# A change to a kernel

A Trainium2 kernel in Tile. Each change is traced through the code before it is run; then its result is given, and at the end why.

## The inputs

From the reference program:

~~~python
D_MODEL = 1024
BATCH = 1
SEQ = 256
DEPTH = 2
GRID_W = 64
CTX_LEN = 256
EPS = 1e-6
DIFF_HEADS = 6
DIFF_DH = 64
DIFF_QK = DIFF_HEADS * 2 * DIFF_DH
DIFF_V = DIFF_HEADS * 2 * DIFF_DH
FOURIER_GROUPS = 4
FOURIER_GC = 64
FOURIER_W = FOURIER_GROUPS * FOURIER_GC
EVEN_IN = 2 * DIFF_QK + DIFF_V + FOURIER_W
EVEN_MIX = DIFF_V + FOURIER_W
Q_BLOCK = 128
ROPE_BASE = 10000.0
ROPE_PAIRS = DIFF_DH // 4
CHUNK = 128
SGU_GROUPS = 8
SGU_GC = 128
SGU_W = SGU_GROUPS * SGU_GC
ODD_IN = 2 * SGU_W
PEER_HEADS = 8
N_KEYS = 128
N_EXPERTS = N_KEYS * N_KEYS
PEER_TOPK = 16
PEER_DQ = 256
PEER_HALF = PEER_DQ // 2
PEER_BLOCK = 128
N_EVEN = (DEPTH + 1) // 2
N_ODD = DEPTH // 2
kernel_name = 'hybrid_diffattn_fourier_sgu_peer_dit'
_drawn_inputs = setup_inputs
def setup_inputs(seed: int = 0) -> dict:
    key = jax.random.key(seed)
    ks = jax.random.split(key, 24)
    D = D_MODEL
    def nrm(k, shape, s):
        return jax.random.normal(k, shape, jnp.float32) * s
    return {
        'x': nrm(ks[0], (BATCH, SEQ, D), 1.0),
        'c': nrm(ks[1], (BATCH, D), 1.0),
        'ctx': nrm(ks[2], (BATCH, CTX_LEN, D), 1.0),
        'c_ctx': nrm(ks[3], (D,), 1.0),
        'ada_w': nrm(ks[4], (DEPTH, D, 6 * D), 0.5 * D ** -0.5),
        'ada_b': nrm(ks[5], (DEPTH, 6 * D), 0.02),
        'norm1_g': 1.0 + nrm(ks[6], (DEPTH, D), 0.02),
        'norm2_g': 1.0 + nrm(ks[7], (DEPTH, D), 0.02),
        'final_g': 1.0 + nrm(ks[8], (D,), 0.02),
        'even_w_in': nrm(ks[9], (N_EVEN, D, EVEN_IN), D ** -0.5),
        'even_w_out': nrm(ks[10], (N_EVEN, EVEN_MIX, D), EVEN_MIX ** -0.5),
        'diff_lambda': nrm(ks[11], (N_EVEN, 4, DIFF_DH), 0.1),
        'diff_norm_g': 1.0 + nrm(ks[12], (N_EVEN, 2 * DIFF_DH), 0.02),
        'odd_w_in': nrm(ks[13], (N_ODD, D, ODD_IN), D ** -0.5),
        'odd_b_in': nrm(ks[14], (N_ODD, ODD_IN), 0.02),
        'sgu_norm_g': 1.0 + nrm(ks[15], (N_ODD, SGU_W), 0.02),
        'sgu_w': nrm(ks[16], (N_ODD, SGU_GROUPS, CHUNK, CHUNK), 0.5 * CHUNK ** -0.5),
        'sgu_b': 1.0 + nrm(ks[17], (N_ODD, SGU_GROUPS, CHUNK), 0.02),
        'odd_w_out': nrm(ks[18], (N_ODD, SGU_W, D), SGU_W ** -0.5),
        'peer_wq': nrm(ks[19], (DEPTH, D, PEER_HEADS * PEER_DQ), D ** -0.5),
        'peer_keys': nrm(ks[20], (DEPTH, PEER_HEADS, 2, N_KEYS, PEER_HALF), PEER_HALF ** -0.5),
        'peer_u': nrm(ks[21], (DEPTH, N_EXPERTS, D), D ** -0.5),
        'peer_v': nrm(ks[22], (DEPTH, N_EXPERTS, D), 0.5),
    }
def setup_inputs(seed=0):
    import zlib
    import numpy as np
    out = dict(_drawn_inputs(seed))
    spreads = {}
    factors = {'norm1_g': 4.394,
     'norm2_g': 9.095,
     'final_g': 9.051,
     'diff_norm_g': 6.034,
     'odd_b_in': 7.672,
     'sgu_norm_g': 50.073,
     'sgu_b': 26.782}
    for name, (base, spread) in spreads.items():
        noise = np.random.default_rng([zlib.crc32(name.encode()), seed]).standard_normal(out[name].shape)
        drawn = base * np.exp(spread * noise) if base else spread * noise
        out[name] = jnp.asarray(drawn.astype(out[name].dtype))
    for name, factor in factors.items():
        out[name] = (out[name] * factor).astype(out[name].dtype)
    return out
~~~

## The kernel

This version passes the check below. Parts that the changes do not touch are left out, as marked.

~~~python
import math
from contextlib import ExitStack
import numpy as np
import concourse.bass as bass
import concourse.tile as tile
from concourse import mybir
from concourse._compat import with_exitstack
F32 = mybir.dt.float32
F32R = mybir.dt.float32r
F16 = mybir.dt.float16
I32 = mybir.dt.int32
U32 = mybir.dt.uint32
AF = mybir.ActivationFunctionType
OP = mybir.AluOpType
AX = mybir.AxisListType
PSUM = bass.MemoryType.PSUM
P = 128
D = 1024
KT = 8
T = 256
EPS = 1e-6
NEG = -3.0e38
LAM_INIT = 0.8 - 0.6 * math.exp(0.0)
C_NORM = 0
C_ADAB = C_NORM + 5 * 8
C_HEADG = C_ADAB + 2 * 48
C_BU = C_HEADG + 1
C_SGUG = C_BU + 8
C_END = C_SGUG + 8
K_ID = 0
K_ONES = K_ID + 128
K_PERM = K_ONES + 128
K_COS = K_PERM + 128
K_SIN = K_COS + 256
K_DFT = K_SIN + 256
K_CH = K_DFT + 1024
K_IOTA = K_CH + 256
K_END = K_IOTA + 128
RAW_BUFS = 4
HL_BUFS = 3
AHEAD = 2
POOL_KT = 5
TB = 4
GSCALE = 16384.0
class Stream:
    def __init__(self, nc, raw_pool, hl_pool):
        self.nc = nc
        self.raw_pool, self.hl_pool = raw_pool, hl_pool
        self.specs = []
        self.raw = {}
        self.hl = {}
        self.loaded = 0
        self.freed = 0
        self.gone = set()
        self.next_split = 0
        self.pos = 0
        self.pool_kt = POOL_KT
    def add(self, src, n, kind):
        for i in range(n):
            self.specs.append((src[i], kind))
    def load(self):
        while self.loaded < len(self.specs) and self.loaded < self.freed + RAW_BUFS:
            t = self.raw_pool.tile([P, 1024], F32, name="raw")
            self.nc.sync.dma_start(t, self.specs[self.loaded][0])
            self.raw[self.loaded] = t
            self.loaded += 1
    def _free(self, n):
        self.gone.add(n)
        while self.freed in self.gone:
            self.gone.remove(self.freed)
            self.freed += 1
        self.load()
    def _split(self, n):
        nc = self.nc
        raw = self.raw.pop(n)
        hi = self.hl_pool.tile([P, KT, P], F32R, name="whi")
        lo = self.hl_pool.tile([P, KT, P], F32R, name="wlo")
# ... lines 78 to 86 left out
    def ahead(self):
        self.load()
        while self.next_split < len(self.specs) and len(self.hl) < AHEAD:
            n = self.next_split
            if n >= self.loaded:
                return
            self.next_split += 1
            if self.specs[n][1] == "split":
                self._split(n)
    def next(self):
        n = self.pos
        assert self.specs[n][1] == "split"
        if n not in self.hl:
            self.ahead()
        self.pos += 1
        return self.hl.pop(n)
    def next_raw(self):
        n = self.pos
        assert self.specs[n][1] == "raw"
        self.load()
        self.pos += 1
        return n, self.raw.pop(n)
@with_exitstack
def trunk(ctx, tc, a, out):
    nc = tc.nc
    ctx.enter_context(tc.manual_schedule())
    stat = ctx.enter_context(tc.tile_pool(name="stat", bufs=1))
    raws = ctx.enter_context(tc.tile_pool(name="raws", bufs=RAW_BUFS))
    hls = ctx.enter_context(tc.tile_pool(name="hls", bufs=HL_BUFS))
    ps = ctx.enter_context(tc.tile_pool(name="ps", bufs=2, space=PSUM))
    V, A_, G = nc.vector, nc.scalar, nc.gpsimd
    def mmb():
        return ps.tile([P, 512], F32, name="mm", bufs=2)
    def gb():
        return ps.tile([P, 512], F32, name="gg", bufs=2)
    def accb():
        return ps.tile([P, 512], F32, name="acc", bufs=4)
    S = Stream(nc, raws, hls)
    S.add(a["ada0h"], 16, "split")
    S.add(a["w_in_v"], 6, "split")
    for h in range(6):
        S.add(a["w_in_k"][h:h + 1], 1, "split")
        S.add(a["ada0t"][5 * h:5 * h + 3], 3, "raw")
        S.add(a["w_in_q"][h:h + 1], 1, "split")
        S.add(a["ada0t"][5 * h + 3:5 * h + 5], 2, "raw")
    S.add(a["w_in_f"], 2, "split")
    S.add(a["ada0t"][30:32], 2, "raw")
    S.add(a["w_out0"], 8, "split")
    def peer_specs(l):
        for i in range(2):
            S.add(a[f"wq{l}"][8 * i:8 * i + 8], 8, "split")
            S.add(a[f"keys{l}"][i:i + 1], 1, "raw")
        S.add(a[f"eu{l}"], 128, "split")
        for i in range(128):
            S.add(a[f"ev{l}"][i:i + 1], 1, "split")
            if l == 0 and i % 2 == 1 and i // 2 < 48:
                S.add(a["ada1t"][i // 2:i // 2 + 1], 1, "raw")
# ... lines 144 to 149 left out
    cT = stat.tile([P, KT, 2], F32, name="cT")
    A_.dma_start(cT, a["cT"])
    cols = stat.tile([P, C_END], F32, name="cols")
    x = stat.tile([P, KT, T], F32, name="x")
    ident = stat.tile([P, P], F32, name="ident")
    ones = stat.tile([P, P], F32, name="ones")
    rep = stat.tile([P, P, TB], F16, name="rep")
    eps = stat.tile([P, 1], F32, name="eps")
# ... lines 158 to 160 left out
    mod = stat.tile([P, 2, 48], F32, name="mod")
    sc1 = stat.tile([P, 8], F32, name="sc1")
    thi = stat.tile([P, KT, T], F32R, name="thi")
    tlo = stat.tile([P, KT, T], F32R, name="tlo")
    def ncol(i, n=1):
        return cols[:, i:i + n]
    cs = stat.tile([P, KT, 2], F32, name="cs")
    A_.activation(cs, cT, AF.Silu)
    def mm3(o, whi, wlo, xhi, xlo, start, stop):
        nc.tensor.matmul(o, lhsT=whi, rhs=xhi, start=start, stop=False)
        nc.tensor.matmul(o, lhsT=whi, rhs=xlo, start=False, stop=False)
        nc.tensor.matmul(o, lhsT=wlo, rhs=xhi, start=False, stop=stop)
    def lin(o, unit, xhi, xlo, order=range(KT)):
        whi, wlo = unit
        for j, k in enumerate(order):
            mm3(o, whi[:, k, :], wlo[:, k, :], xhi[:, k, :], xlo[:, k, :], j == 0, j == KT - 1)
    def wide(outs, units, acts):
        for half, get in enumerate(units):
            whi, wlo = get()
            for i, (o, (th, tl)) in enumerate(zip(outs, acts)):
                for k in range(4):
                    kk = half * 4 + k
                    wh = whi[:, 2 * k:2 * k + 2, :].rearrange("p a c -> p (a c)")
                    wl = wlo[:, 2 * k:2 * k + 2, :].rearrange("p a c -> p (a c)")
                    nc.tensor.matmul(o, lhsT=th[:, kk, :], rhs=wh, start=kk == 0 and i % 2 == 0, stop=False,
                                     skip_group_check=True)
                    nc.tensor.matmul(o, lhsT=th[:, kk, :], rhs=wl, start=False, stop=False,
                                     skip_group_check=True)
                    nc.tensor.matmul(o, lhsT=tl[:, kk, :], rhs=wh, start=False, stop=kk == 7 and i % 2 == 1,
                                     skip_group_check=True)
    class Norm:
        def __init__(self, pool, src):
            self.pool, self.src, self.late, self.n = pool, src, [], 0
            self.p = gb()
        def feed(self, k, lag=0):
            sq = self.pool.tile([P, T], F32, name="sq", bufs=3)
            A_.activation(sq, self.src[:, k, :], AF.Square)
            self.late.append(sq)
            self.drain(lag)
        def drain(self, lag=0):
            while len(self.late) > lag:
                nc.tensor.matmul(self.p[:, :T], lhsT=ones, rhs=self.late.pop(0), start=self.n == 0,
                                 stop=self.n == KT - 1)
                self.n += 1
        def rstd(self):
            self.drain()
            r = self.pool.tile([P, T], F32, name="rr", bufs=1)
            A_.activation(r, self.p[:, :T], AF.Sqrt, bias=eps, scale=1.0 / D)
            q = self.pool.tile([P, T], F32, name="rq", bufs=1)
            V.reciprocal(q, r)
            return q
        def apply(self, scale, shift, hi, lo):
            r = self.rstd()
            for k in range(KT):
                t = self.pool.tile([P, T], F32, name="nt", bufs=3)
                e = G if k % 3 == 2 else V
                e.tensor_tensor(t, self.src[:, k, :], r, op=OP.mult)
                h = self.pool.tile([P, T], F32, name="nh", bufs=2)
                V.tensor_scalar(h, t, scale[:, k:k + 1], shift[:, k:k + 1], op0=OP.mult, op1=OP.add)
                A_.activation(hi[:, k, :], h, AF.Copy)
                V.tensor_tensor(lo[:, k, :], h, hi[:, k, :].bitcast(F32), op=OP.subtract)
    def mod_scale(o, sc, g):
        V.scalar_tensor_tensor(o, sc, 1.0, g, op0=OP.add, op1=OP.mult)
    def split_to(hi, lo, src):
        A_.activation(hi, src, AF.Copy)
        V.tensor_tensor(lo, src, hi.bitcast(F32), op=OP.subtract)
    def residual(nrm, d, p, gate):
        V.scalar_tensor_tensor(x[:, d, :], p, gate, x[:, d, :], op0=OP.mult, op1=OP.add)
        nrm.feed(d, lag=2)
    with ExitStack() as mx:
        hst = ExitStack()
        hp = hst.enter_context(tc.tile_pool(name="m0h", bufs=1, side="right"))
        chi = hp.tile([P, KT, T], F32R, name="chi")
        clo = hp.tile([P, KT, T], F32R, name="clo")
        big = mx.enter_context(tc.tile_pool(name="m0", bufs=1))
        cst = big.tile([P, K_END], F32, name="cst")
        vt = big.tile([P, 4, 768], F32, name="vt")
        ft = big.tile([P, 2, 256], F32, name="ft")
        acc = [big.tile([P, 1024], F32, name=f"acca{i}") for i in range(2)]
        mhi = big.tile([P, KT, T], F32R, name="mhi")
        mlo = big.tile([P, KT, T], F32R, name="mlo")
        lamb = big.tile([P, 256], F32, name="lamb")
        with tc.tile_pool(name="m0n", bufs=2) as npl:
            xc = npl.tile([P, KT, T], F32, name="xc", bufs=1)
# ... lines 245 to 248 left out
            csr = npl.tile([P, KT, 4], F32R, name="csr", bufs=1)
            A_.activation(csr[:, :, 0:2], cs, AF.Copy)
            V.tensor_tensor(csr[:, :, 2:4], cs, csr[:, :, 0:2].bitcast(F32), op=OP.subtract)
            nc0, nx0 = Norm(npl, xc), Norm(npl, x)
            pa = [accb() for _ in range(4)]
            for i in range(16):
# ... lines 255 to 262 left out
                (nc0 if i < 8 else nx0).feed(k)
            ar = npl.tile([4, 2048], F32, name="ar", bufs=1)
# ... lines 265 to 273 left out
            modc = npl.tile([P, 2, 16], F32, name="modc", bufs=1)
            sc1c = npl.tile([P, 8], F32, name="sc1c", bufs=1)
# ... lines 276 to 280 left out
            nc0.apply(sc1c, modc[:, 0, 0:8], chi, clo)
            nx0.apply(sc1, mod[:, 0, 0:8], thi, tlo)
        tmp = mx.enter_context(tc.tile_pool(name="m0t", bufs=2))
        A_.dma_start(cst, a["consts"])
        A_.dma_start(lamb, a["lam"].to_broadcast([P, 256]))
        na = [0]
        def ada0(n):
            for _ in range(n):
                i = na[0]
                v, k = divmod(i, KT)
                ac = acc[v % 2]
                m, u = S.next_raw()
                if k == 0:
                    V.tensor_scalar(ac, u, cs[:, k, 0:1], None, op0=OP.mult)
                else:
                    V.scalar_tensor_tensor(ac, u, cs[:, k, 0:1], ac, op0=OP.mult, op1=OP.add)
                S._free(m)
                na[0] += 1
        def ada_cols(ac, layer, vec, c0, n):
            p = gb()
            for c in range(n):
                nc.tensor.matmul(p[:, c:c + 1], lhsT=ac[:, c * P:(c + 1) * P], rhs=ones[:, 0:1],
                                 start=True, stop=True)
            o = vec * 8 + c0
            V.tensor_tensor(mod[:, layer, o:o + n], p[:, :n], ncol(C_ADAB + layer * 48 + o, n), op=OP.add)
        acts = ([(chi[:, :, i * P:(i + 1) * P], clo[:, :, i * P:(i + 1) * P]) for i in range(2)]
                + [(thi[:, :, i * P:(i + 1) * P], tlo[:, :, i * P:(i + 1) * P]) for i in range(2)])
        def unit():
            u = S.next()
            S.ahead()
            return u
        for c in range(3):
            banks = [accb() for _ in range(2)]
            wide([banks[i // 2][:, (i % 2) * 256:(i % 2) * 256 + 256] for i in range(4)], [unit, unit], acts)
            for i in range(4):
# ... lines 316 to 318 left out
        lw = big.tile([P, 4], F32, name="lw")
        lt = big.tile([P, 64], F32, name="lt")
# ... lines 321 to 328 left out
        def rope_a(src_ps):
            s = tmp.tile([P, T], F32, name="rs")
            A_.activation(s, src_ps, AF.Copy)
            return s
        def rope_b(s, dst):
            p = gb()
            nc.tensor.matmul(p[:, :T], lhsT=cst[:, K_PERM:K_PERM + P], rhs=s, start=True, stop=True)
            m = tmp.tile([P, T], F32, name="rm")
            V.tensor_tensor(m, p[:, :T], cst[:, K_SIN:K_SIN + T], op=OP.mult)
            c = tmp.tile([P, T], F32, name="rc")
            G.tensor_tensor(c, s, cst[:, K_COS:K_COS + T], op=OP.mult)
            V.tensor_tensor(dst, m, c, op=OP.add)
        def scores(qh, kh, qt):
            E, z = [], []
            for m in range(2):
# ... lines 344 to 346 left out
                mx8 = tmp.tile([P, 8], F32, name="mx8", bufs=4)
                V.tensor_reduce(mx8[:, 0:1], p, axis=AX.X, op=OP.max)
                V.tensor_scalar(mx8[:, 1:2], mx8[:, 0:1], -0.125, None, op0=OP.mult)
                e = tmp.tile([P, 512], F32, name="e", bufs=4)
# ... lines 351 to 355 left out
            e2 = tmp.tile([P, 512], F32, name="e2", bufs=1)
            V.tensor_scalar(e2, E[1], z[1][:, 4:5], None, op0=OP.mult)
            aa = tmp.tile([P, 512], F32, name="aa", bufs=2)
            V.scalar_tensor_tensor(aa, E[0], z[0][:, 3:4], e2, op0=OP.mult, op1=OP.add)
            return aa
        def attend(h, aas):
            aT = tmp.tile([P, 4, T], F32, name="aT", bufs=1)
# ... lines 363 to 371 left out
            o = tmp.tile([P, T], F32, name="oo")
            A_.activation(o, p[:, :T], AF.Copy)
            sq = tmp.tile([P, T], F32, name="osq")
            A_.activation(sq, p[:, :T], AF.Square)
            return h, o, sq
        def head_norm(h, o, sq):
            pn = gb()
            nc.tensor.matmul(pn[:, :T], lhsT=ones, rhs=sq, start=True, stop=True)
            r = tmp.tile([P, T], F32, name="orr", bufs=1)
            A_.activation(r, pn[:, :T], AF.Sqrt, bias=eps, scale=1.0 / 128)
            q = tmp.tile([P, T], F32, name="orq", bufs=1)
            V.reciprocal(q, r)
            o2 = tmp.tile([P, T], F32, name="oo2", bufs=1)
            V.tensor_tensor(o2, o, q, op=OP.mult)
            o3 = tmp.tile([P, T], F32, name="oo3", bufs=1)
            V.tensor_scalar(o3, o2, ncol(C_HEADG), 1.0 - LAM_INIT, op0=OP.mult, op1=OP.mult)
            split_to(mhi[:, h, :], mlo[:, h, :], o3)
        st = {}
        def heads(h):
            if 0 <= h - 1 < 6:
                qh, kh = st.pop(("qk", h - 1))
                st["a", h - 1] = [scores(qh, kh, qt) for qt in range(2)]
            if ("o", h - 3) in st:
                head_norm(*st.pop(("o", h - 3)))
            if 0 <= h - 2 < 6:
                st["o", h - 2] = attend(h - 2, st.pop(("a", h - 2)))
        for h in range(6):
            kh = tmp.tile([P, 2 * T], F32, name="kh")
            qh = tmp.tile([P, T], F32, name="qh")
            p = mmb()
            u = S.next()
            ada0(3)
            S.ahead()
# ... lines 405 to 409 left out
            u = S.next()
            ada0(2)
            S.ahead()
# ... lines 413 to 417 left out
            if h in (1, 3, 5):
                v = h // 2
                ada_cols(acc[v % 2], 0, 2 + v, 0, 8)
# ... lines 421 to 426 left out
        ada0(2)
        heads(7)
        ada_cols(acc[1], 0, 5, 0, 8)
        fx = []
        for ct in range(2):
# ... lines 432 to 436 left out
            f = tmp.tile([P, 512], F32, name="fx")
# ... lines 438 to 440 left out
        for ct in range(2):
# ... lines 442 to 445 left out
            y = tmp.tile([P, T], F32, name="oo3", bufs=1)
            A_.activation(y, p2[:, :T], AF.Copy)
            split_to(mhi[:, 6 + ct, :], mlo[:, 6 + ct, :], y)
        nrm = Norm(tmp, x)
# ... lines 450 to 455 left out
        mod_scale(sc1, mod[:, 0, 32:40], ncol(C_NORM + 16, 8))
        nrm.apply(sc1, mod[:, 0, 24:32], thi, tlo)
    def peer(layer):
        with ExitStack() as px:
            sm = px.enter_context(tc.tile_pool(name="sm", bufs=1))
            wsp = px.enter_context(tc.tile_pool(name="wsp", bufs=2))
            i1T = sm.tile([P, T], F16, name="i1T")
            i2T = sm.tile([P, T], F16, name="i2T")
            gT = [sm.tile([P, T], F16, name=f"gT{i}") for i in range(2)]
            A = [px.enter_context(tc.tile_pool(name="A0", bufs=1)).tile([P, 64, T], F32, name="A0"), None]
            rt = ExitStack()
            rp = rt.enter_context(tc.tile_pool(name="rp", bufs=1))
            sc = rp.tile([P, 2, 16, P], F32, name="sc")
            with tc.tile_pool(name="rq", bufs=2) as rq:
                for half in range(2):
                    qp = rq.tile([P, 8, T], F32, name="qp", bufs=1)
# ... lines 472 to 491 left out
            def routing():
                Vv_ = rp.tile([P, 2, 16, 16], F32, name="V")
                I = rp.tile([P, 2, 16, 16], U32, name="I")
                If = rp.tile([P, 2, 16, 16], F32, name="If")
                cand = rp.tile([P, 8, 112], F32, name="cand")
                CV = rp.tile([P, 2, 8, 16], F32, name="CV")
                CI = rp.tile([P, 8, 16], U32, name="CI")
                ab = [rp.tile([P, 8, 16], I32, name=f"ab{i}") for i in range(4)]
                af = [rp.tile([P, 8, 16], F32, name=f"af{i}") for i in range(4)]
                sel = rp.tile([P, 8, 16], F32, name="sel")
                i16 = rp.tile([P, 16], F32, name="i16")
                V.tensor_copy(i16, rep[:, :16, 0])
                oh = rp.tile([P, 4, 16, 16], F32, name="oh")
                pick = [rp.tile([P, 2, 8, 16], F32, name=f"pick{i}") for i in range(2)]
                gt = rp.tile([P, 2, 8, 16], F32, name="gt")
                gs = rp.tile([P, 2, 8], F32, name="gs")
                gi = rp.tile([P, 2, 8], F32, name="gi")
                yield
                for tt in range(2):
                    for l in range(16):
                        s = sc[:, tt, l, :]
                        v, i = Vv_[:, tt, l], I[:, tt, l]
                        s2 = rp.tile([P, P], F32, name="s2", bufs=2)
# ... lines 515 to 530 left out
                    for h in range(8):
                        s = cand[:, h, :]
                        s2 = rp.tile([P, P], F32, name="s2", bufs=2)
# ... lines 534 to 584 left out
            def gphase(hf):
                late = None
                for b in range(T // 8):
                    pg = gb()
                    for q in range(8 // TB):
                        t0 = b * 8 + q * TB
                        o2 = wsp.tile([P, P, TB], F16, name="o2")
                        o1 = wsp.tile([P, 64, TB], F16, name="o1", bufs=1)
                        og = [wsp.tile([P, 64, TB], F16, name=f"og{j}") for j in range(2)]
                        V.tensor_tensor(o2, rep, i2T[:, None, t0:t0 + TB].to_broadcast([P, P, TB]),
                                        op=OP.is_equal)
                        V.tensor_tensor(o1, rep[:, hf * 64:hf * 64 + 64],
                                        i1T[:, None, t0:t0 + TB].to_broadcast([P, 64, TB]), op=OP.is_equal)
                        for j in range(2):
                            V.tensor_tensor(og[j], o1, gT[j][:, None, t0:t0 + TB].to_broadcast([P, 64, TB]),
                                            op=OP.mult)
                        if late:
                            late()
                        late = mult_in(hf, pg, o2, og, b, q)
                        yield
                late()
                yield
            def mult_in(hf, pg, o2, og, b, q):
                def f():
                    for t in range(TB):
                        for j in range(2):
                            nc.tensor.matmul(pg[:, (q * TB + t) * 64:(q * TB + t + 1) * 64],
                                             lhsT=o2[:, :, t], rhs=og[j][:, :, t], start=j == 0, stop=j == 1)
                    if q == 8 // TB - 1:
                        av = A[hf][:, :, b * 8:b * 8 + 8].rearrange("p i t -> p t i")
                        V.scalar_tensor_tensor(av, pg.rearrange("p (t i) -> p t i", i=64), 1.0 / GSCALE, av,
                                               op0=OP.mult, op1=OP.mult)
                return f
            def run(gen, n):
                for _ in range(n):
                    if next(gen, "end") == "end":
                        return True
                return False
# ... lines 623 to 625 left out
            for i in range(128):
                if i == 64:
# ... lines 628 to 631 left out
                    A[1] = px.enter_context(tc.tile_pool(name="A1", bufs=1)).tile([P, 64, T], F32, name="A1")
# ... lines 633 to 637 left out
                run(r, 2) if i < 64 else run(g0, 1)
# ... lines 639 to 642 left out
            na = 0
            pacc = None
            due = []
            def wsplit(i):
                split_to(thi[:, i % 4, :], tlo[:, i % 4, :], A[i // 64][:, i % 64, :])
            wsplit(0)
            for i in range(128):
# ... lines 650 to 665 left out
                if layer == 0 and i % 2 == 1 and i // 2 < 48:
                    if na % 8 == 0:
                        pacc = [mmb(), mmb()]
                    m, u = S.next_raw()
                    kt = na % 8
                    for hh in range(2):
                        uu = u[:, hh * 512:(hh + 1) * 512]
                        if kt == 0:
                            V.tensor_scalar(pacc[hh], uu, cs[:, kt, 0:1], None, op0=OP.mult)
                        else:
                            V.scalar_tensor_tensor(pacc[hh], uu, cs[:, kt, 0:1], pacc[hh],
                                                   op0=OP.mult, op1=OP.add)
                    S._free(m)
                    S.ahead()
                    if kt == 7:
                        am = wsp.tile([P, 1024], F32, name="am", bufs=1)
                        for hh in range(2):
                            A_.activation(am[:, hh * 512:(hh + 1) * 512], pacc[hh], AF.Copy)
                        due = [(am, na // 8, hh) for hh in range(4)]
                    na += 1
                elif due:
                    am, vec, hh = due.pop(0)
                    ada_cols(am[:, hh * 256:], 1, vec, 2 * hh, 2)
                if i < 62:
                    run(g1, 1 if i % 32 else 2)
            return [(y[d // 2][:, (d % 2) * T:(d % 2) * T + T], mod[:, layer, 40 + d:41 + d]) for d in range(8)]
    yg = peer(0)
    with ExitStack() as mx:
        big = mx.enter_context(tc.tile_pool(name="m1", bufs=1))
        tmp = mx.enter_context(tc.tile_pool(name="m1t", bufs=2))
        nrm = Norm(tmp, x)
        mod_scale(sc1, mod[:, 1, 8:16], ncol(C_NORM + 8, 8))
        for d, (p, g) in enumerate(yg):
            residual(nrm, d, p, g)
        nrm.apply(sc1, mod[:, 1, 0:8], thi, tlo)
        bvb = big.tile([P, 1024], F32, name="bvb")
        A_.dma_start(bvb, a["bv"].to_broadcast([P, 1024]))
        bsb = big.tile([P, 8, P], F32, name="bsb")
        A_.dma_start(bsb.rearrange("p g c -> p (g c)"), a["bs"].to_broadcast([P, 1024]))
        ut = big.tile([P, 8, T], F32, name="ut")
        vv = big.tile([P, 2, 1024], F32, name="vv")
        vn = big.tile([P, 2, 1024], F32, name="vn")
        st1 = big.tile([P, 16], F32, name="st1")
        for c in range(4):
            bank = accb()
            wide([bank[:, i * 256:i * 256 + 256] for i in range(2)], [unit, unit], acts[2:])
            for tt in range(2):
                z = tmp.tile([P, 256], F32, name="z")
# ... lines 714 to 726 left out
        mhi = big.tile([P, KT, T], F32R, name="m1hi")
        mlo = big.tile([P, KT, T], F32R, name="m1lo")
        for g in range(8):
# ... lines 730 to 733 left out
            s = tmp.tile([P, 2, P], F32, name="s")
# ... lines 735 to 737 left out
            mm = tmp.tile([P, T], F32, name="m")
# ... lines 739 to 742 left out
        nrm = Norm(tmp, x)
# ... lines 744 to 747 left out
        mod_scale(sc1, mod[:, 1, 32:40], ncol(C_NORM + 24, 8))
        nrm.apply(sc1, mod[:, 1, 24:32], thi, tlo)
    yg = peer(1)
    with tc.tile_pool(name="fin", bufs=2) as fin:
        nrm = Norm(fin, x)
# ... lines 753 to 755 left out
        o = fin.tile([P, KT, T], F32, name="fo", bufs=1)
# ... lines 757 to 761 left out
def _shape_constants():
    c = np.zeros((P, K_END), np.float32)
    c[:, K_ID:K_ID + P] = np.eye(P)
    c[:, K_ONES:K_ONES + P] = 1.0
    perm = np.zeros((P, P))
    for m in range(2):
        for i in range(64):
            q, r = divmod(i, 16)
            s = m * 64 + (q ^ 1) * 16 + r
            perm[s, m * 64 + i] = -1.0 if q % 2 == 0 else 1.0
    c[:, K_PERM:K_PERM + P] = perm
    rows = T // 64
    rr = np.repeat(np.arange(rows, dtype=np.float32), 64)
    cc = np.tile(np.arange(64, dtype=np.float32), rows)
    inv = (np.float32(10000.0) ** (-np.arange(16, dtype=np.float32) / np.float32(16))).astype(np.float32)
    ar = (rr[:, None] * inv).astype(np.float32)
    ac = (cc[:, None] * inv).astype(np.float32)
    ang = np.concatenate([ar, ar, ac, ac], axis=-1).astype(np.float64)
    c[:, K_COS:K_COS + T] = np.tile(np.cos(ang).T, (2, 1))
    c[:, K_SIN:K_SIN + T] = np.tile(np.sin(ang).T, (2, 1))
    j = np.arange(T)
    th = 2 * np.pi * ((j[:, None] * j[None, :]) % T) / T
    cs = np.concatenate([np.cos(th), np.sin(th)], axis=1) / 128.0
    c[:, K_DFT:K_DFT + 512] = cs[:P]
    c[:, K_DFT + 512:K_DFT + 1024] = cs[P:]
    j = np.arange(64)
    th = 2 * np.pi * ((j[:, None] * j[None, :]) % 64) / 64
    for g in range(2):
        c[g * 64:(g + 1) * 64, K_CH + g * 64:K_CH + (g + 1) * 64] = np.cos(th)
        c[g * 64:(g + 1) * 64, K_CH + P + g * 64:K_CH + P + (g + 1) * 64] = -np.sin(th)
    c[:, K_IOTA:K_IOTA + P] = np.arange(P)
    return c
def _units(w):
    n = w.shape[1] // P
    return np.ascontiguousarray(w.reshape(KT, P, n, P).transpose(2, 1, 0, 3)).reshape(n, P, 1024)
def _wide(w):
    n = w.shape[1] // 256
    return np.ascontiguousarray(w.reshape(2, 4, P, n, 256).transpose(3, 0, 2, 1, 4)).reshape(2 * n, P, 1024)
def _long(w):
    n = w.shape[1] // 1024
    return np.ascontiguousarray(w.reshape(KT, P, n, 1024).transpose(2, 0, 1, 3)).reshape(KT * n, P, 1024)
def _cols(v):
    return np.asarray(v).reshape(-1, P).T
def _layout(i):
    f = {k: np.asarray(v) for k, v in i.items()}
    a = {}
    a["xT"] = _cols_tokens(f["x"][0])
    a["ctxT"] = _cols_tokens(f["ctx"][0])
    a["cT"] = np.ascontiguousarray(np.stack([_cols(f["c"][0]), _cols(f["c_ctx"])], axis=-1))
    a["cols"] = np.ascontiguousarray(np.concatenate(
        [_cols(f["norm1_g"][0]), _cols(f["norm1_g"][1]), _cols(f["norm2_g"][0]), _cols(f["norm2_g"][1]),
         _cols(f["final_g"]), _cols(f["ada_b"][0]), _cols(f["ada_b"][1]), _cols(f["diff_norm_g"][0]),
         _cols(f["odd_b_in"][0, :1024]), _cols(f["sgu_norm_g"][0])], axis=1))
    a["consts"] = _shape_constants()
    a["lam"] = np.ascontiguousarray(f["diff_lambda"].reshape(1, 256))
    a["ada0h"] = _long(f["ada_w"][0][:, :2048])
    a["ada0t"] = _long(f["ada_w"][0][:, 2048:])
    a["ada1t"] = _long(f["ada_w"][1])
    w = f["even_w_in"][0]
    a["w_in_q"] = _units(w[:, :768])
    a["w_in_k"] = _units(w[:, 768:1536])
    a["w_in_v"] = _wide(w[:, 1536:2304])
    a["w_in_f"] = _wide(w[:, 2304:])
    a["w_out0"] = _units(f["even_w_out"][0])
    a["o_in_u"] = _units(f["odd_w_in"][0][:, :1024])
    a["o_in_v"] = _wide(f["odd_w_in"][0][:, 1024:])
    a["bv"] = np.ascontiguousarray(f["odd_b_in"][:, 1024:])
    a["bs"] = np.ascontiguousarray(f["sgu_b"].reshape(1, 1024))
    a["sgu_wT"] = np.ascontiguousarray(f["sgu_w"][0].transpose(2, 0, 1)).reshape(1, P, 1024)
    a["w_out1"] = _units(f["odd_w_out"][0])
    for l in range(2):
        a[f"wq{l}"] = _units(f["peer_wq"][l])
        k = f["peer_keys"][l].reshape(2, 8, P, P)
        a[f"keys{l}"] = np.ascontiguousarray(k.transpose(0, 3, 1, 2)).reshape(2, P, 1024)
        e = f["peer_u"][l].reshape(P, P, KT, P)
        a[f"eu{l}"] = np.ascontiguousarray(e.transpose(0, 3, 2, 1)).reshape(P, P, 1024)
        a[f"ev{l}"] = np.ascontiguousarray(f["peer_v"][l]).reshape(P, P, 1024)
    return a
def _cols_tokens(t):
    return np.ascontiguousarray(t.reshape(T, KT, P).transpose(2, 1, 0))
def kernel(**inputs):
# ... lines 843 to 847 left out
    for n, v in arrays.items():
        aps[n] = nc.dram_tensor(f"in_{n}", v.shape, mybir.dt.from_np(v.dtype), kind="ExternalInput").ap()
    out = nc.dram_tensor("out_0_dram", (P, KT, T), F32, kind="ExternalOutput").ap()
# ... lines 851 to 856 left out
~~~

## The check

Each version is built for the chip and then run in the instruction-level simulator with its race detector on. The run must end, and the outputs must be finite and agree with the reference within bounds. A version can fail by a data race, a semaphore race, a deadlock, NaN or inf, wrong values, a read of memory that it has not written, or a refusal by the build. The simulator fills memory that was never written with NaN and refuses most reads of bytes that still belong to an earlier tile. Tile gives a tile its slot at its first write; tiles of one tag take their slots in the order in which the code first writes them, while other ready work may be reordered; a deadlock over slots is found when the kernel is built.

## Change 1, to the kernel above

~~~diff
--- before.py
+++ after.py
@@ -126,11 +126,8 @@
     S.add(a["w_in_v"], 6, "split")
     for h in range(6):
         S.add(a["w_in_k"][h:h + 1], 1, "split")
-        S.add(a["ada0t"][5 * h:5 * h + 3], 3, "raw")
         S.add(a["w_in_q"][h:h + 1], 1, "split")
-        S.add(a["ada0t"][5 * h + 3:5 * h + 5], 2, "raw")
     S.add(a["w_in_f"], 2, "split")
-    S.add(a["ada0t"][30:32], 2, "raw")
     S.add(a["w_out0"], 8, "split")
     def peer_specs(l):
         for i in range(2):
@@ -139,8 +136,6 @@
         S.add(a[f"eu{l}"], 128, "split")
         for i in range(128):
             S.add(a[f"ev{l}"][i:i + 1], 1, "split")
-            if l == 0 and i % 2 == 1 and i // 2 < 48:
-                S.add(a["ada1t"][i // 2:i // 2 + 1], 1, "raw")
     peer_specs(0)
     S.add(a["o_in_v"], 8, "split")
     S.add(a["o_in_u"], 8, "split")
@@ -175,26 +170,31 @@
         for j, k in enumerate(order):
             mm3(o, whi[:, k, :], wlo[:, k, :], xhi[:, k, :], xlo[:, k, :], j == 0, j == KT - 1)
     def wide(outs, units, acts):
-        for half, get in enumerate(units):
-            whi, wlo = get()
-            for i, (o, (th, tl)) in enumerate(zip(outs, acts)):
-                for k in range(4):
-                    kk = half * 4 + k
-                    wh = whi[:, 2 * k:2 * k + 2, :].rearrange("p a c -> p (a c)")
-                    wl = wlo[:, 2 * k:2 * k + 2, :].rearrange("p a c -> p (a c)")
-                    nc.tensor.matmul(o, lhsT=th[:, kk, :], rhs=wh, start=kk == 0 and i % 2 == 0, stop=False,
-                                     skip_group_check=True)
-                    nc.tensor.matmul(o, lhsT=th[:, kk, :], rhs=wl, start=False, stop=False,
-                                     skip_group_check=True)
-                    nc.tensor.matmul(o, lhsT=tl[:, kk, :], rhs=wh, start=False, stop=kk == 7 and i % 2 == 1,
-                                     skip_group_check=True)
+        parts = [get() for get in units]
+        for i0 in range(0, len(outs), 2):
+            for half, (whi, wlo) in enumerate(parts):
+                for i in range(i0, i0 + 2):
+                    o, (th, tl) = outs[i], acts[i]
+                    for k in range(4):
+                        kk = half * 4 + k
+                        wh = whi[:, 2 * k:2 * k + 2, :].rearrange("p a c -> p (a c)")
+                        wl = wlo[:, 2 * k:2 * k + 2, :].rearrange("p a c -> p (a c)")
+                        nc.tensor.matmul(o, lhsT=th[:, kk, :], rhs=wh, start=kk == 0 and i % 2 == 0,
+                                         stop=False, skip_group_check=True)
+                        nc.tensor.matmul(o, lhsT=th[:, kk, :], rhs=wl, start=False, stop=False,
+                                         skip_group_check=True)
+                        nc.tensor.matmul(o, lhsT=tl[:, kk, :], rhs=wh, start=False,
+                                         stop=kk == 7 and i % 2 == 1, skip_group_check=True)
     class Norm:
-        def __init__(self, pool, src):
-            self.pool, self.src, self.late, self.n = pool, src, [], 0
+        def __init__(self, pool, src, scale=None):
+            self.pool, self.src, self.late, self.n, self.scale = pool, src, [], 0, scale
             self.p = gb()
+            self.xs = pool.tile([P, KT, T], F32, name="xs", bufs=1) if scale is not None else None
         def feed(self, k, lag=0):
             sq = self.pool.tile([P, T], F32, name="sq", bufs=3)
             A_.activation(sq, self.src[:, k, :], AF.Square)
+            if self.xs is not None:
+                V.tensor_scalar(self.xs[:, k, :], self.src[:, k, :], self.scale[:, k:k + 1], None, op0=OP.mult)
             self.late.append(sq)
             self.drain(lag)
         def drain(self, lag=0):
@@ -209,16 +209,60 @@
             q = self.pool.tile([P, T], F32, name="rq", bufs=1)
             V.reciprocal(q, r)
             return q
-        def apply(self, scale, shift, hi, lo):
+        def apply(self, shift, hi, lo):
             r = self.rstd()
             for k in range(KT):
-                t = self.pool.tile([P, T], F32, name="nt", bufs=3)
-                e = G if k % 3 == 2 else V
-                e.tensor_tensor(t, self.src[:, k, :], r, op=OP.mult)
-                h = self.pool.tile([P, T], F32, name="nh", bufs=2)
-                V.tensor_scalar(h, t, scale[:, k:k + 1], shift[:, k:k + 1], op0=OP.mult, op1=OP.add)
-                A_.activation(hi[:, k, :], h, AF.Copy)
-                V.tensor_tensor(lo[:, k, :], h, hi[:, k, :].bitcast(F32), op=OP.subtract)
+                t = self.pool.tile([P, T], F32, name="nt", bufs=4)
+                e = G if k in (2, 4, 6) else V
+                e.tensor_tensor(t, self.xs[:, k, :], r, op=OP.mult)
+                A_.activation(hi[:, k, :], t, AF.Identity, bias=shift[:, k:k + 1])
+                V.scalar_tensor_tensor(lo[:, k, :], t, shift[:, k:k + 1], hi[:, k, :].bitcast(F32),
+                                       op0=OP.add, op1=OP.subtract)
+        def normed(self):
+            r = self.rstd()
+            for k in range(KT):
+                (G if k % 2 else V).tensor_tensor(self.src[:, k, :], self.src[:, k, :], r, op=OP.mult)
+    adas = ctx.enter_context(tc.tile_pool(name="adas", bufs=2))
+    class Ada:
+        def __init__(self, src, layer, first, acc):
+            self.src, self.layer, self.first, self.acc = src, layer, first, acc
+            self.tiles, self.loaded, self.n, self.due = {}, 0, 0, []
+            self.load(2)
+        def load(self, upto):
+            while self.loaded < min(upto, self.src.shape[0]):
+                t = adas.tile([P, 512], F32, name="ada")
+                nc.sync.dma_start(t, self.src[self.loaded])
+                self.tiles[self.loaded] = t
+                self.loaded += 1
+        def step(self, n=1):
+            for _ in range(n):
+                if self.n >= self.src.shape[0]:
+                    return
+                self.load(self.n + 1)
+                chunk, k = divmod(self.n, KT)
+                u = self.tiles.pop(self.n)
+                if k == 0:
+                    self.ac = self.acc()
+                    V.tensor_scalar(self.ac, u, cs[:, k, 0:1], None, op0=OP.mult)
+                else:
+                    V.scalar_tensor_tensor(self.ac, u, cs[:, k, 0:1], self.ac, op0=OP.mult, op1=OP.add)
+                if k == KT - 1:
+                    self.due.append((chunk, self.ac))
+                self.n += 1
+        def cols(self, copy=None):
+            while self.due:
+                chunk, ac = self.due.pop(0)
+                if copy:
+                    am = copy()
+                    A_.activation(am, ac, AF.Copy)
+                    ac = am
+                p = gb()
+                for c in range(4):
+                    nc.tensor.matmul(p[:, c:c + 1], lhsT=ac[:, c * P:(c + 1) * P], rhs=ones[:, 0:1],
+                                     start=True, stop=True)
+                o = self.first + 4 * chunk
+                V.tensor_tensor(mod[:, self.layer, o:o + 4], p[:, :4],
+                                ncol(C_ADAB + self.layer * 48 + o, 4), op=OP.add)
     def mod_scale(o, sc, g):
         V.scalar_tensor_tensor(o, sc, 1.0, g, op0=OP.add, op1=OP.mult)
     def split_to(hi, lo, src):
@@ -236,7 +280,6 @@
         cst = big.tile([P, K_END], F32, name="cst")
         vt = big.tile([P, 4, 768], F32, name="vt")
         ft = big.tile([P, 2, 256], F32, name="ft")
-        acc = [big.tile([P, 1024], F32, name=f"acca{i}") for i in range(2)]
         mhi = big.tile([P, KT, T], F32R, name="mhi")
         mlo = big.tile([P, KT, T], F32R, name="mlo")
         lamb = big.tile([P, 256], F32, name="lamb")
@@ -249,7 +292,9 @@
             csr = npl.tile([P, KT, 4], F32R, name="csr", bufs=1)
             A_.activation(csr[:, :, 0:2], cs, AF.Copy)
             V.tensor_tensor(csr[:, :, 2:4], cs, csr[:, :, 0:2].bitcast(F32), op=OP.subtract)
-            nc0, nx0 = Norm(npl, xc), Norm(npl, x)
+            xn = npl.tile([P, KT, T], F32, name="xn", bufs=1)
+            A_.dma_start(xn, a["xT"])
+            nc0, nx0 = Norm(npl, xc), Norm(npl, xn)
             pa = [accb() for _ in range(4)]
             for i in range(16):
                 v, k = divmod(i, KT)
@@ -260,7 +305,15 @@
                         rhs = unit[j].rearrange("p a b -> p (a b)")[:, c * 512:c * 512 + 512]
                         nc.tensor.matmul(pa[2 * v + c][0:4, :], lhsT=csr[:, k, :], rhs=rhs,
                                          start=k == 0 and j == 0, stop=k == KT - 1 and j == 1)
-                (nc0 if i < 8 else nx0).feed(k)
+                if i == 8:
+                    nc0.normed()
+                if i < 8:
+                    nc0.feed(k)
+                elif i < 12:
+                    nx0.feed(2 * (i - 8))
+                    nx0.feed(2 * (i - 8) + 1)
+                elif i == 12:
+                    nx0.normed()
             ar = npl.tile([4, 2048], F32, name="ar", bufs=1)
             pt = mmb()
             for i in range(4):
@@ -278,31 +331,18 @@
                 V.tensor_tensor(dst, pv[:, :, 2 + j], modc[:, 1, :], op=OP.add)
             mod_scale(sc1c, modc[:, 0, 8:16], ncol(C_NORM, 8))
             mod_scale(sc1, mod[:, 0, 8:16], ncol(C_NORM, 8))
-            nc0.apply(sc1c, modc[:, 0, 0:8], chi, clo)
-            nx0.apply(sc1, mod[:, 0, 0:8], thi, tlo)
+            for src, sc, shift, hi, lo in ((xc, sc1c, modc[:, 0, 0:8], chi, clo),
+                                           (xn, sc1, mod[:, 0, 0:8], thi, tlo)):
+                for k in range(KT):
+                    h = npl.tile([P, T], F32, name="nh", bufs=3)
+                    V.tensor_scalar(h, src[:, k, :], sc[:, k:k + 1], shift[:, k:k + 1],
+                                    op0=OP.mult, op1=OP.add)
+                    A_.activation(hi[:, k, :], h, AF.Copy)
+                    (G if k % 2 else V).tensor_tensor(lo[:, k, :], h, hi[:, k, :].bitcast(F32), op=OP.subtract)
         tmp = mx.enter_context(tc.tile_pool(name="m0t", bufs=2))
         A_.dma_start(cst, a["consts"])
         A_.dma_start(lamb, a["lam"].to_broadcast([P, 256]))
-        na = [0]
-        def ada0(n):
-            for _ in range(n):
-                i = na[0]
-                v, k = divmod(i, KT)
-                ac = acc[v % 2]
-                m, u = S.next_raw()
-                if k == 0:
-                    V.tensor_scalar(ac, u, cs[:, k, 0:1], None, op0=OP.mult)
-                else:
-                    V.scalar_tensor_tensor(ac, u, cs[:, k, 0:1], ac, op0=OP.mult, op1=OP.add)
-                S._free(m)
-                na[0] += 1
-        def ada_cols(ac, layer, vec, c0, n):
-            p = gb()
-            for c in range(n):
-                nc.tensor.matmul(p[:, c:c + 1], lhsT=ac[:, c * P:(c + 1) * P], rhs=ones[:, 0:1],
-                                 start=True, stop=True)
-            o = vec * 8 + c0
-            V.tensor_tensor(mod[:, layer, o:o + n], p[:, :n], ncol(C_ADAB + layer * 48 + o, n), op=OP.add)
+        ada0 = Ada(a["ada0t"], 0, 16, lambda: tmp.tile([P, 512], F32, name="acca"))
         acts = ([(chi[:, :, i * P:(i + 1) * P], clo[:, :, i * P:(i + 1) * P]) for i in range(2)]
                 + [(thi[:, :, i * P:(i + 1) * P], tlo[:, :, i * P:(i + 1) * P]) for i in range(2)])
         def unit():
@@ -311,7 +351,10 @@
             return u
         for c in range(3):
             banks = [accb() for _ in range(2)]
+            ada0.cols()
+            ada0.load(ada0.n + 2)
             wide([banks[i // 2][:, (i % 2) * 256:(i % 2) * 256 + 256] for i in range(4)], [unit, unit], acts)
+            ada0.step(9)
             for i in range(4):
                 A_.activation(vt[:, i, c * 256:(c + 1) * 256],
                               banks[i // 2][:, (i % 2) * 256:(i % 2) * 256 + 256], AF.Copy)
@@ -399,34 +442,32 @@
             kh = tmp.tile([P, 2 * T], F32, name="kh")
             qh = tmp.tile([P, T], F32, name="qh")
             p = mmb()
-            u = S.next()
-            ada0(3)
-            S.ahead()
+            u = unit()
+            ada0.load(ada0.n + 2)
+            ada0.step(3)
             for (xh, xl), o in (((chi, clo), p[:, 0:T]), ((thi, tlo), p[:, T:])):
                 lin(o, u, xh, xl)
             A_.activation(kh[:, 0:T], p[:, 0:T], AF.Copy)
             ks = rope_a(p[:, T:])
             p = mmb()
-            u = S.next()
-            ada0(2)
-            S.ahead()
+            u = unit()
+            ada0.load(ada0.n + 2)
+            ada0.step(3)
             lin(p[:, :T], u, thi, tlo)
             qs = rope_a(p[:, :T])
             rope_b(ks, kh[:, T:])
             rope_b(qs, qh)
             st["qk", h] = (qh, kh)
-            if h in (1, 3, 5):
-                v = h // 2
-                ada_cols(acc[v % 2], 0, 2 + v, 0, 8)
+            ada0.cols()
             heads(h)
         heads(6)
         bank = mmb()
         wide([bank[:, i * 256:i * 256 + 256] for i in range(2)], [unit, unit], acts[2:])
         A_.activation(ft.rearrange("p t c -> p (t c)"), bank, AF.Copy)
         hst.close()
-        ada0(2)
         heads(7)
-        ada_cols(acc[1], 0, 5, 0, 8)
+        ada0.step(64)
+        ada0.cols()
         fx = []
         for ct in range(2):
             p = accb()
@@ -446,15 +487,15 @@
             y = tmp.tile([P, T], F32, name="oo3", bufs=1)
             A_.activation(y, p2[:, :T], AF.Copy)
             split_to(mhi[:, 6 + ct, :], mlo[:, 6 + ct, :], y)
-        nrm = Norm(tmp, x)
+        mod_scale(sc1, mod[:, 0, 32:40], ncol(C_NORM + 16, 8))
+        nrm = Norm(tmp, x, sc1)
         for d in range(8):
             p = mmb()
             u = S.next()
             S.ahead()
             lin(p[:, :T], u, mhi, mlo, (0, 1, 2, 3, 4, 6, 7, 5))
             residual(nrm, d, p[:, :T], mod[:, 0, 16 + d:17 + d])
-        mod_scale(sc1, mod[:, 0, 32:40], ncol(C_NORM + 16, 8))
-        nrm.apply(sc1, mod[:, 0, 24:32], thi, tlo)
+        nrm.apply(mod[:, 0, 24:32], thi, tlo)
     def peer(layer):
         with ExitStack() as px:
             sm = px.enter_context(tc.tile_pool(name="sm", bufs=1))
@@ -635,14 +676,13 @@
                 S.ahead()
                 lin(p[:, :T], u, thi, tlo)
                 A_.activation(A[i // 64][:, i % 64, :], p[:, :T], AF.Gelu_apprx_tanh)
-                run(r, 2) if i < 64 else run(g0, 1)
+                run(r, 1 + i % 2) if i < 64 else run(g0, 1)
             while not run(g0, 1):
                 pass
             g1 = gphase(1)
             y = [accb() for _ in range(4)]
-            na = 0
-            pacc = None
-            due = []
+            if layer == 0:
+                ada1 = Ada(a["ada1t"], 1, 0, mmb)
             def wsplit(i):
                 split_to(thi[:, i % 4, :], tlo[:, i % 4, :], A[i // 64][:, i % 64, :])
             wsplit(0)
@@ -663,29 +703,11 @@
                                      skip_group_check=True)
                     nc.tensor.matmul(o, lhsT=elo[:, d, :], rhs=whi, start=False, stop=i == 127 and d % 2 == 1,
                                      skip_group_check=True)
-                if layer == 0 and i % 2 == 1 and i // 2 < 48:
-                    if na % 8 == 0:
-                        pacc = [mmb(), mmb()]
-                    m, u = S.next_raw()
-                    kt = na % 8
-                    for hh in range(2):
-                        uu = u[:, hh * 512:(hh + 1) * 512]
-                        if kt == 0:
-                            V.tensor_scalar(pacc[hh], uu, cs[:, kt, 0:1], None, op0=OP.mult)
-                        else:
-                            V.scalar_tensor_tensor(pacc[hh], uu, cs[:, kt, 0:1], pacc[hh],
-                                                   op0=OP.mult, op1=OP.add)
-                    S._free(m)
-                    S.ahead()
-                    if kt == 7:
-                        am = wsp.tile([P, 1024], F32, name="am", bufs=1)
-                        for hh in range(2):
-                            A_.activation(am[:, hh * 512:(hh + 1) * 512], pacc[hh], AF.Copy)
-                        due = [(am, na // 8, hh) for hh in range(4)]
-                    na += 1
-                elif due:
-                    am, vec, hh = due.pop(0)
-                    ada_cols(am[:, hh * 256:], 1, vec, 2 * hh, 2)
+                if layer == 0:
+                    if i % 4 == 3:
+                        ada1.cols(lambda: wsp.tile([P, 512], F32, name="am", bufs=1))
+                    ada1.load(ada1.n + 2)
+                    ada1.step(1)
                 if i < 62:
                     run(g1, 1 if i % 32 else 2)
             return [(y[d // 2][:, (d % 2) * T:(d % 2) * T + T], mod[:, layer, 40 + d:41 + d]) for d in range(8)]
@@ -693,11 +715,11 @@
     with ExitStack() as mx:
         big = mx.enter_context(tc.tile_pool(name="m1", bufs=1))
         tmp = mx.enter_context(tc.tile_pool(name="m1t", bufs=2))
-        nrm = Norm(tmp, x)
         mod_scale(sc1, mod[:, 1, 8:16], ncol(C_NORM + 8, 8))
+        nrm = Norm(tmp, x, sc1)
         for d, (p, g) in enumerate(yg):
             residual(nrm, d, p, g)
-        nrm.apply(sc1, mod[:, 1, 0:8], thi, tlo)
+        nrm.apply(mod[:, 1, 0:8], thi, tlo)
         bvb = big.tile([P, 1024], F32, name="bvb")
         A_.dma_start(bvb, a["bv"].to_broadcast([P, 1024]))
         bsb = big.tile([P, 8, P], F32, name="bsb")
@@ -740,13 +762,13 @@
             split_to(mhi[:, g, :], mlo[:, g, :], mm)
         S._free(m)
         S.ahead()
-        nrm = Norm(tmp, x)
+        mod_scale(sc1, mod[:, 1, 32:40], ncol(C_NORM + 24, 8))
+        nrm = Norm(tmp, x, sc1)
         for d in range(8):
             p = mmb()
             lin(p[:, :T], unit(), mhi, mlo)
             residual(nrm, d, p[:, :T], mod[:, 1, 16 + d:17 + d])
-        mod_scale(sc1, mod[:, 1, 32:40], ncol(C_NORM + 24, 8))
-        nrm.apply(sc1, mod[:, 1, 24:32], thi, tlo)
+        nrm.apply(mod[:, 1, 24:32], thi, tlo)
     yg = peer(1)
     with tc.tile_pool(name="fin", bufs=2) as fin:
         nrm = Norm(fin, x)
@@ -797,9 +819,9 @@
 def _wide(w):
     n = w.shape[1] // 256
     return np.ascontiguousarray(w.reshape(2, 4, P, n, 256).transpose(3, 0, 2, 1, 4)).reshape(2 * n, P, 1024)
-def _long(w):
-    n = w.shape[1] // 1024
-    return np.ascontiguousarray(w.reshape(KT, P, n, 1024).transpose(2, 0, 1, 3)).reshape(KT * n, P, 1024)
+def _long(w, c=1024):
+    n = w.shape[1] // c
+    return np.ascontiguousarray(w.reshape(KT, P, n, c).transpose(2, 0, 1, 3)).reshape(KT * n, P, c)
 def _cols(v):
     return np.asarray(v).reshape(-1, P).T
 def _layout(i):
@@ -815,8 +837,8 @@
     a["consts"] = _shape_constants()
     a["lam"] = np.ascontiguousarray(f["diff_lambda"].reshape(1, 256))
     a["ada0h"] = _long(f["ada_w"][0][:, :2048])
-    a["ada0t"] = _long(f["ada_w"][0][:, 2048:])
-    a["ada1t"] = _long(f["ada_w"][1])
+    a["ada0t"] = _long(f["ada_w"][0][:, 2048:], 512)
+    a["ada1t"] = _long(f["ada_w"][1], 512)
     w = f["even_w_in"][0]
     a["w_in_q"] = _units(w[:, :768])
     a["w_in_k"] = _units(w[:, 768:1536])
~~~

### Trace

1. Hunks in order.
- Stream specs: the `ada0t` and `ada1t` "raw" entries leave `S`.
- `wide`: both units are fetched first and the loop runs pair by pair; tags `whi`/`wlo` (3 slots), PSUM `acc`/`mm`.
- `Norm`: optional `xs` tile [P,8,256] fp32, new `apply` with `nt` bufs=4, new in-place `normed`.
- New pool `adas` (tag `ada`, 2 slots of [P,512]) and class `Ada`.
- `acca0/1` leave `big`; `xn` is added to `npl`; feeds are rescheduled; inline scale and split with `nh` bufs=3.
- `ada0` calls in the V loop, head loop and tail; tag `acca` in `tmp` (2 slots), PSUM `gg`.
- `mod_scale` moves ahead of each `Norm(tmp, x, sc1)`.
- `run(r, 1 + i % 2)`; `ada1` with accumulators from `mmb`, tag `am` [P,512].
- `_long(w, 512)` for both ada tails.

2. Stream. Does each removed spec lose its consumer? The 30+2 `ada0t` specs went with `ada0(3)`, `ada0(2)` six times and the last `ada0(2)`. The 48 `ada1t` specs went with the `next_raw` in the peer loop. Positions stay aligned. `_split` is partly left out.

3. `wide` slots. `parts = [get() for get in units]` calls `unit` twice. At entry `hl` holds units n, n+1. The first call pops n and splits n+2 into the third slot. The second pops n+1 and splits n+3, which needs the slot of n. The readers of n are now written after that split. They are TensorE matmuls whose inputs are `chi/clo/thi/tlo`, n, n+1 and the banks, all produced earlier in program order. The copies into `vt` for chunk c-1 precede the split on ScalarE. The split waits, the matmuls run and release the slot, so no cycle forms.

4. `wide` flags. Bank 0: half 0, i=0, kk=0 has `start=True`; i=1 never starts; half 1 continues both; the stop falls on i=1, kk=7. The Trainium skill, page PSUM — Partial Sum Buffer, says a start clears the written-bits of the whole bank, so columns 256..511 overwrite on first touch. One start per bank, disjoint columns: the sums are right.

5. First norms. `nc0.feed(k)` covers i=0..7, k=0..7; `nc0.normed()` at i=8 follows the eighth matmul with `stop`. `nx0` is fed 0,1 at i=8 up to 6,7 at i=11 and normed at i=12. `xn` is written by `A_.dma_start(xn, a["xT"])`, so `x` keeps the raw values for the residual. `rr`/`rq` (1 slot) pass from nc0 to nx0 after the `normed` readers, which are earlier in order. h = normed·sc + shift equals the old formula.

6. `ada0` indices. `ada0t` is 4096 columns / 512 = 8 chunks × 8 = 64 units, index chunk·8+k by the transpose (2,0,1,3), matching `divmod(self.n, KT)`. Chunk c writes `mod[:, 0, 16+4c : 20+4c]`, so columns 16..47 are covered. Steps: 27 in the V loop, 36 in the heads, n=63, and `step(64)` does the last one. The final `cols()` precedes `mod_scale(sc1, mod[:, 0, 32:40], ...)`.

7. `ada` slots. `load(n+2)` leaves tiles n, n+1 live; `step` loads n+2 only after the reader of n is written. Two slots suffice.

8. `acca` slots. V loop: c=0 ends at n=9 (chunk 0 due, 1 open); `cols` at c=1 frees chunk 0 before chunk 2 opens at n=16; c=2 opens chunk 3 at n=24 after chunk 1 is freed and ends at n=27 with chunk 2 due. Does chunk 4 collide? h=0 runs n=27..32 and opens chunk 4 at n=32, while chunks 2 and 3 both hold slots and `ada0.cols()` comes only after `rope_b`. The VectorE write at n=32 needs the slot of chunk 2, released by four matmuls written later in the same trip.

9. Follow that wait. The kernel enters `tc.manual_schedule()`, whose rules are not printed, but if queues keep written order the TensorE queue at h=0 is: K `lin`, Q `lin`, the `rope_b(ks)` matmul (gg tile A), the `rope_b(qs)` matmul (gg tile B), then the `cols` matmuls on a third `gb()` tile. `gg` has `bufs=2`, so the third tile needs A's slot. A is read by `V.tensor_tensor(m, p[:, :T], cst[...])`, which sits on VectorE behind the blocked `V.tensor_scalar(self.ac, ...)` of n=32. That is a cycle: n=32 waits for the `acca` slot of chunk 2, which waits for the `cols` matmuls, which wait for a `gg` slot, which waits for the rope multiply queued behind n=32. Recount: after c=0 n=9, c=1 n=18, c=2 n=27. `cols` at c=2 sees due = chunk 1 (closed at n=15). Chunk 2 closes at n=23, chunk 3 opens at n=24 and closes at n=31. First `step(3)`: 27,28,29. Second: 30,31,32, and 32 = 4·8, k=0. The count stands. A scheduler free to move the rope multiply ahead would break the cycle, since it depends on nothing blocked; a manual schedule points the other way.

10. Later heads. n=33..38, 39..44, 45..50, 51..56, 57..62: each opens at most one chunk with only its predecessor live, after a `cols` at the end of every trip. No further collision there.

11. Space. Pool `m0n` gains `xn` (8 KiB) and 1 KiB of `nh`, loses `nt` (3 KiB); `big` loses 8 KiB; `adas` adds 4 KiB throughout. Pool `m0t` gains `acca` 4 KiB, `xs` 8 KiB and 1 KiB of `nt`, less 2 KiB of `nh`. In that phase the net is 11 + 4 − 8 = +7 KiB. Printed tiles: stat about 26 KiB, raws 16, hls 24, adas 4, m0h 16, m0 about 40, m0t about 63, near 190 KiB of 208. In `peer`: 70 + A0 and A1 128 = 198 KiB, sm 2, wsp o2 2, o1 0.5, og 2, am 2, near 206.5 KiB. Net growth there is +4 − 2 = 2 KiB in layer 0. In bytes: stat 64+468+8192+512+512+1024+4+384+32+16384+64 = 27640; streams 40960; adas 4096; A 131072; sm 2048; wsp 6656; total 212472 against about 212,800, before padding and unprinted tiles. About 350 bytes remain, so a refusal is possible but not shown.

12. New `apply`. `xs[:, k]` is written in `feed` after `residual` updates `x[:, d]`, with `sc1` written beforehand. hi is Identity with a [P,1] bias into F32R; lo = (t+shift) − hi. GpSimd operands are all SBUF. The final `Norm(fin, x)` has no scale; its use is left out.

13. `ada1`. 96 units; chunk j closes at i=8j+7, after that trip's `cols`, and is drained at i=8j+11, before chunk j+2 takes its `mm` slot at 8j+16. Chunk 11 drains at i=99. The fp32 PSUM accumulator is the only PSUM input, and it is copied to SBUF `am` before serving as lhsT.

14. `run(r, 1 + i % 2)` gives 96 advances instead of 128; the drain at `i == 64` is left out.

15. Weighing. The slot cycle of steps 8 and 9 arises in the first head trip, earliest of all, and is certain if queues keep written order. The tight space of step 11 is possible only. The forecast is a deadlock over the `acca` and `gg` slots, found at build.

Verdict before the run: it deadlocks (chance of passing: 22 in 100).

### Result

The version deadlocked.

~~~text
DeadlockException: Deadlock detected!
Tile gg_1072 (needed by I-1073, InstMatmult from kernel.py::261) is waiting for a slot of tag 'gg' (without tag= or offset=, a tile's tag is its name) of pool 'ps' (bufs=2); all of that tag's slots are held by gg_1058, gg_1065.
Tile raw_1092 (needed by I-1093, InstDMACopy from kernel.py::64) is waiting for a slot of tag 'raw' (without tag= or offset=, a tile's tag is its name) of pool 'raws' (bufs=4); all of that tag's slots are held by raw_1020, raw_803, raw_810, raw_952.
Tile acca_1030 (needed by I-1031, InstTensorScalarPtr from kernel.py::246) is waiting for a slot of tag 'acca' (without tag= or offset=, a tile's tag is its name) of pool 'm0t' (bufs=2); all of that tag's slots are held by acca_777, acca_924.
If the tiles on a line above must be live at the same time, raise bufs= for their tag or give some of them another tag.
  line 873, in kernel: with tile.TileContext(nc) as tc:
~~~

## Trying a fix

Steps 8 and 9 found this fault: acca_1030 is chunk 4 at n=32, acca_777 and acca_924 are chunks 2 and 3, gg_1072 is the tile in `cols`, and gg_1058 and gg_1065 are the rope tiles. The raw_1092 line is likely a consequence.

~~~diff
--- before.py
+++ after.py
@@ -360,4 +360,5 @@
                               banks[i // 2][:, (i % 2) * 256:(i % 2) * 256 + 256], AF.Copy)
         V.tensor_copy(rep, cst[:, K_IOTA:K_IOTA + P][:, :, None].to_broadcast([P, P, TB]))
+        ada0.cols()
         lw = big.tile([P, 4], F32, name="lw")
         lt = big.tile([P, 64], F32, name="lt")
~~~

Chunk 2, closed at n=23, is now drained before the heads, so chunk 4 finds its slot released by earlier matmuls. Chunks 5, 6 and 7 open at n=40, 48 and 56 with only the predecessor live, and `ada1` drains in time. The added `gg` tile is read at once, and no space is added. The remaining risks are the tight SBUF total of step 11 and the left-out drain of `routing`, so passing is likely but not certain. Chance of passing: 83 in 100.

The patched version passed the check.

The run confirms that draining chunk 2 before the heads ends the deadlock; the patched version was not run on a chip. The patch cures the fault: the third accumulator's slot is released by matmuls written before it. No part of the change is given up, and only one drain moves earlier, ahead of the first head's matmuls. Its `gg` tile moves with it and is not an added one, since `cols` takes one `gb()` tile per chunk in either version. Its space is shown to fit. `ada1` needed no mending, and no hunk was tested alone.

## Why change 1 failed

The rule, from the message and the code: a tag with `bufs=2` cannot give a third tile a slot until the readers of an earlier one finish, so, with the engines kept in written order, those readers must neither be queued behind the third tile's first write nor wait, through another slot, for work that is.

The kernel before the change had two fixed tiles, `acca0` and `acca1`, and `ada_cols` drained each at a fixed head before it was filled again.

On a chip. The build stops while the instructions are being ordered, so no program exists and nothing reaches a chip.

The trace in hindsight. Steps 8 and 9 decided it, with the right cause. Step 11 miscounts `cols`: `C_END` is 153, so the tile takes 612 bytes, not 468, which makes the printed total 212616 and leaves about 200 bytes, not about 350. Its rounded figures of about 26 KiB for `stat` and near 206.5 KiB in `peer` are each about 1 KiB low. Step 9 rested on a guess about `tc.manual_schedule()`; the message shows that the rope multiply was not moved ahead. Steps 2, 12 and 14 rested on left-out lines, and step 11 on partial sums. The patched version adds no tile and keeps the rest of the change, so its pass settles the space doubt of step 11 and bears out steps 3 and 14: the split in `wide` closes no cycle, and 96 advances with the left-out drain do no harm.

To carry over. When fixed accumulators become pooled tiles with two slots and their drain is called on a different rhythm than their fill, count by hand the trip at which a third tile opens. Check that the drain of the oldest neither stands behind the blocked write on the same engine nor waits for work that does, such as the reader that frees a slot which the drain needs. A drain written later on another engine is safe if it waits for no such work, as the matmuls of step 3 show.
